# Transformer block: gated linear and latent attention, gated merge, squared-activation feed-forward

A Trainium2 kernel in Tile, and a series of changes to it. Each change is traced through the code, then its result is given.

The kernel takes 512 tokens of width 1024 through an input layer norm, a gated linear attention branch and a latent softmax attention branch, a gated merge, and a feed-forward part in four chunks. Most fp32 operands of products are split into a high and a low F32R part, and TensorE sums the partial products, usually three, in PSUM tiles of tags `mm` and `px`, four banks each. A single list `stream` holds the weight blocks in order of use; `pump` fetches and splits them ahead, and `weights` calls it before it returns a block. Heads, transposes and norms are Python generators that `tick` and `finish` advance between matmuls, so the traced program interleaves them. Recorded tile dependencies, slot releases per tag and `issue_after` edges order everything.

## The inputs

The reference program's inputs, by name, type and shape:

~~~text
x: float32 [1, 512, 1024]
positions: int32 [1, 512]
ln_in_g: float32 [1024]
ln_in_b: float32 [1024]
w_in: float32 [1, 1024, 5840]
w_gla_a2: float32 [1, 16, 512]
b_gla_a2: float32 [1, 512]
gla_norm_g: float32 [1, 1024]
w_o_gla: float32 [1, 1024, 1024]
q_a_norm_g: float32 [1, 384]
w_q_b: float32 [1, 384, 1536]
kv_a_norm_g: float32 [1, 256]
w_kv_b: float32 [1, 256, 2048]
w_o_mla: float32 [1, 1024, 1024]
b_gate: float32 [1, 2048]
w_out: float32 [1, 1024, 1024]
ln1_g: float32 [1, 1024]
ln1_b: float32 [1, 1024]
w_ff1: float32 [1, 1024, 4096]
w_ff2: float32 [1, 4096, 1024]
ln2_g: float32 [1, 1024]
ln2_b: float32 [1, 1024]
~~~

## The kernel

This version passes the check below. Parts that the changes do not touch are left out, as marked.

~~~python
import math
from contextlib import ExitStack
import numpy as np
import concourse.bass as bass
import concourse.tile as tile
from concourse import mybir
from concourse._compat import with_exitstack
F32 = mybir.dt.float32
F32R = mybir.dt.float32r
BF = mybir.dt.bfloat16
I32 = mybir.dt.int32
U8 = mybir.dt.uint8
AF = mybir.ActivationFunctionType
ALU = mybir.AluOpType
AX = mybir.AxisListType
P = 128
T = 512
D = 1024
NT = T // P
NK = D // P
LN_EPS = 1e-5
RMS_EPS = 1e-6
GH = 4
HV = 256
MH = 8
QR = 384
KVR = 256
NOPE = 128
ROPE = 64
HQ = NOPE + ROPE
DFF = 4 * D
ALPHA = 2.0 ** 0.25
C_Q, C_K, C_V, C_R, C_A, C_G = 0, 512, 1024, 2048, 3072, 3792
LAT = 720
LQ = 16
LKV = 400
LKR = 656
MAGIC = 12582912.0
# ... lines 39 to 41 left out
PI_F = float(np.nextafter(np.float32(math.pi), np.float32(0.0)))
LEVELS = (1, 2, 4, 8, 16, 32, 64)
PACK_A = P + 2 * NK
PACK_B = 3 + 2 + NK + GH + 2 * NK + 2 * NK + P + 32
@with_exitstack
def tile_hybrid_block(ctx: ExitStack, tc: tile.TileContext, I, out, dbg=None):
    nc = tc.nc
    dbg = dbg or {}
    consts = ctx.enter_context(tc.tile_pool(name="consts", bufs=1))
    pa = ctx.enter_context(tc.tile_pool(name="pa", bufs=32))
    pb = ctx.enter_context(tc.tile_pool(name="pb", bufs=22))
    sm = ctx.enter_context(tc.tile_pool(name="sm", bufs=4))
    pm = ctx.enter_context(tc.tile_pool(name="pm", bufs=4, space=bass.MemoryType.PSUM))
    px = ctx.enter_context(tc.tile_pool(name="px", bufs=4, space=bass.MemoryType.PSUM))
    pd = ctx.enter_context(tc.tile_pool(name="pd", bufs=1, space=bass.MemoryType.DRAM))
    uid = [0]
    def nm(s):
        uid[0] += 1
        return f"{s}_{uid[0]}"
    TAG_C = ('h0', 'qn', 'PT1', 'res', 'bc', 'T1', 'T2')
    TAG_W = {'wraw': 3, 'whi': 2, 'wlo': 2}
    def A(shape, dt=F32, n="a"):
        tag, bufs = ("C", 8) if n in TAG_C else (n, TAG_W[n]) if n in TAG_W else ("A", 24)
        return pa.tile(shape, dt, tag=tag, bufs=bufs, name=nm(n))
    def B(shape, dt=F32, n="b"):
        return pb.tile(shape, dt, tag="B", name=nm(n))
    def S(shape, dt=F32, n="s"):
        return sm.tile(shape, dt, tag=n, name=nm(n))
    def DR(shape, n):
        n = nm(n)
        return pd.tile(shape, F32, tag=n, name=n)
    def MM(n="mm"):
        return pm.tile([P, T], F32, tag="mm", name=nm(n))
    def PX(shape=(P, T), dt=F32, n="px"):
        return px.tile(list(shape), dt, tag="px", name=nm(n))
    def f(ap):
        return ap.bitcast(F32)
# ... lines 79 to 84 left out
    def bcast_row(name):
        t = A([P, D], F32, "bc")
        src = I[name]
        nc.scalar.dma_start(t, bass.AP(tensor=src.tensor, offset=src.offset, ap=[[0, P], [1, D]]))
        return t
    def split(src, hi, lo, scale=None):
        if scale is None:
            act(hi, src, AF.Copy)
            return vtt(lo, src, f(hi), op=ALU.subtract)
        else:
            act(hi, src, AF.Copy, scale=scale)
            return stt(lo, src, scale, f(hi), op0=ALU.mult, op1=ALU.subtract)
    ca = consts.tile([P, PACK_A], F32, name="ca")
    nc.scalar.dma_start(ca, I["c_pack_a"])
    xt = []
    def load_x(*tts):
        for tt in tts:
            t = A([P, D], F32, "x")
            for c in (slice(0, T), slice(T, D)) if tt == 0 else (slice(0, D),):
                nc.sync.dma_start(t[:, c], I["x"][tt * P:(tt + 1) * P, c])
            xt.append(t)
# ... lines 106 to 109 left out
    mhalf = consts.tile([P, 8], F32, name="mhalf")
    nc.vector.memset(mhalf, -0.5)
    identr = consts.tile([P, P], F32R, name="identr")
    identb = consts.tile([P, P], BF, name="identb")
    negb = consts.tile([P, P], BF, name="negb")
    stream = []
    st = {"dma": 0, "spl": 0, "gates": ()}
    DMA_AHEAD, SPLIT_AHEAD = 2, 1
    later = {}
    def plan(name, c0, n, k_lo=0, k_hi=None, heads=None, res=False, per=2):
        w = I[name]
        K = w.shape[0] // P
        k_hi = K if k_hi is None else k_hi
        idx = []
        for k0 in range(k_lo, k_hi, per):
            nk = min(per, k_hi - k0)
            if heads is None:
                src = w.rearrange("(k p) n -> p k n", p=P)
                dmas = [(slice(0, nk), src[:, k0:k0 + nk, c0:c0 + n], None)]
            else:
                hw, h0, nh = heads
                src = w.rearrange("(k p) (h c) -> p k h c", p=P, c=hw)
                cw = n // nh
                dmas = [(kk, src[:, k0 + kk, h0:h0 + nh, c0:c0 + cw], cw) for kk in range(nk)]
            idx.append(len(stream))
            stream.append({"dmas": dmas, "nk": nk, "n": n, "res": res})
        return {"idx": idx, "nk": k_hi - k_lo, "per": per}
    def fetch(n):
        while st["dma"] < min(len(stream), n):
# ... lines 139 to 148 left out
            e["raw"] = raw
    def pump(i):
        fetch(i + 1 + DMA_AHEAD)
        while st["spl"] < min(len(stream), i + 2 + SPLIT_AHEAD):
            e = stream[st["spl"]]
            if st["spl"] > i + e.get("ahead", SPLIT_AHEAD) and not e["res"]:
                break
            nk, n = e["nk"], e["n"]
            hi, lo = [A([P, nk, T * 2 // nk], F32R, w) for w in HOME["a" if e["res"] else e.get("home", "w")]]
            raw = e["src"]() if "src" in e else e.pop("raw")
            with ExitStack() as gates:
                for g in st["gates"]:
                    gates.enter_context(tc.issue_after(g.ins))
                st["ins"] = act(hi[:, :nk, :n], raw[:, :nk, :n], AF.Copy)
                st["lo"] = vtt(lo[:, :nk, :n], raw[:, :nk, :n], f(hi[:, :nk, :n]), op=ALU.subtract)
            st["gates"] = ()
            e["w"] = (hi, lo)
            if "post" in e:
                e["post"](raw)
            if "post2" in e:
                later[st["spl"] + 2] = lambda p=e["post2"], r=raw: p(r)
            later.pop(st["spl"], lambda: None)()
            st["spl"] += 1
    def weights(pl, k):
        per = pl["per"]
        i = pl["idx"][k // per]
        pump(i)
        hi, lo = stream[i]["w"]
        return hi[:, k % per, :], lo[:, k % per, :]
    active = []
    def spawn(g):
        active.append(g)
        return g
    def step(g):
        try:
            next(g)
        except StopIteration:
            active.remove(g)
    WID = [2]
    def tick(width):
        for g in list(active[:width or WID[0]]):
            step(g)
    def finish(*gs):
        while any(g in active for g in gs):
            for g in list(active):
                if g in gs:
                    step(g)
    def part(x, i, c):
        return x[i][:, c] if isinstance(x, tuple) else x[:, i, c]
    def gemm_fm(pl, xs, n, evac, width=None, toks=slice(0, T), accs=None, guard=None):
        na = n // P
        accs = accs or [MM() for _ in range(na)]
        for k in range(pl["nk"]):
            hi, lo = weights(pl, k)
            xh, xl = part(xs[k], 0, toks), part(xs[k], 1, toks)
            first, last = k == 0, k == pl["nk"] - 1
            for a in range(na):
                c = slice(a * P, (a + 1) * P)
                o = accs[a][:, toks]
                mm(o, hi[:, c], xh, start=first, stop=False)
                mm(o, hi[:, c], xl, start=False, stop=False)
                mm(o, lo[:, c], xh, start=False, stop=last)
            if not last:
                tick(width)
        if guard:
            guard()
        if evac is not None:
            for a in range(na):
                evac(a, accs[a])
                if a == na // 2 - 1:
                    pump(pl["idx"][-1] + 1)
        tick(width)
        return accs
    def gemm_tm(pls, xs, n, evac, width=None, tts=range(NT), guard=None, ks=None, accs=None, new=None, fine=False):
        accs = {} if accs is None else accs
        share = n <= 256 and len(pls) == 1 and len(tts) == NT
        nk = pls[0]["nk"]
        for k in ks or range(nk):
            ws = [weights(pl, k) for pl in pls]
            first, last = k == 0, k == nk - 1
            for tt in tts:
                c = slice(tt * P, (tt + 1) * P)
                xh, xl = xs[k][:, 0, c], xs[k][:, 1, c]
                for j, (hi, lo) in enumerate(ws):
                    if first:
                        if share and tt % 2:
                            accs[tt, j] = accs[tt - 1, j][:, 256:]
                        else:
                            accs[tt, j] = (new or MM)()
                    o = accs[tt, j][:, :n]
                    opens = first and not (share and tt % 2)
                    mm(o, xh, hi[:, :n], start=opens, stop=False, skip_group_check=share)
                    mm(o, xh, lo[:, :n], start=False, stop=False, skip_group_check=share)
                    mm(o, xl, hi[:, :n], start=False, stop=last, skip_group_check=share)
                if fine:
                    tick(width)
            if not last and not fine:
                tick(width)
        if evac is None:
            return accs
        if guard:
            guard()
        todo = [(tt, j) for tt in tts for j in range(len(pls))]
        for i, (tt, j) in enumerate(todo):
            evac(tt, j, accs[tt, j])
            if i == len(todo) // 2 - 1:
                pump(pls[-1]["idx"][-1] + 1)
        tick(width)
    HOMES = "wwrawarawawawa"
    half = LAT // 2
    PL = {}
# ... lines 260 to 266 left out
    def plan_qr(g):
        PL["qr", g] = plan("w_q_b", NOPE, 4 * ROPE, heads=(HQ, 4 * g, 4))
    for mb in range(2):
        PL["g", 0, mb] = plan("w_in", C_G + mb * T, T)
    WQ = {}
    HOME = {"w": ("whi", "wlo"), "r": ("wraw", "wraw"), "a": ("xh", "xl")}
    FMO = (("11", 0), ("21", 1), ("t1", 2), ("22", 5), ("t2", 3), ("t3", 6), ("t4", 4))
    HELD = (("21", "f1"),)
    UNITS = {"g1": ("w_in", C_G + D), "f1": ("w_ff1", 3 * D)}
    def plan_src(key, seq, homes):
        PL[key] = []
        for n, op in enumerate(seq):
            PL[key].append(len(stream))
            stream.append({"src": lambda q=(key, op): WQ[q], "nk": 2, "n": T, "res": False, "ahead": 2,
                           "home": homes[n % len(homes)]})
    def u_src(key, i, j, g):
        name, c0 = UNITS[key]
        src = I[name].rearrange("(k p) n -> p k n", p=P)
        c0 += j * T + g * 256
        return src[:, i:8:2, c0:c0 + 256]
    def u_sum(key, a, to, g, x, new=None):
        src = WQ[key, (a, g)]
        t = WQ[key, (to, g)] = src if new is None else new
        with tc.issue_after(st["lo"].ins):
            vtt(t, src, x, op=ALU.add)
    def plan_unit(key, ops=[op for op, _ in FMO]):
        for op in ops:
            for g in range(2):
                PL[key, op, g] = len(stream)
                e = {"nk": 4, "n": 256, "res": False}
                if op[0] != "t" and (op, key) not in HELD:
                    e["dmas"] = [(slice(0, 4), u_src(key, int(op[0]) - 1, int(op[1]) - 1, g), None)]
                else:
                    e["src"] = lambda q=(key, (op, g)): WQ[q]
                if op == "22":
                    e["post"] = lambda raw, q=(key, "t1", "t2", g): u_sum(*q, raw)
                    if key == "f1":
                        e["post2"] = lambda raw, q=(key, "12", "t3", g): u_sum(*q, raw)
                elif op == "t2":
                    e["post2" if key == "f1" else "post"] = lambda raw, q=(key, "t2", "t4", g): u_sum(*q, WQ[q[0], ("21", q[3])])
                stream.append(e)
    plan_unit("g1")
    plan_qr(0)
    PL["yg", 0] = plan("w_o_gla", 0, T)
    def plan_pair(pr):
        PL["qn", pr] = plan("w_q_b", 0, 2 * P, heads=(HQ, 2 * pr, 2))
        PL["kn", pr] = plan("w_kv_b", 0, 2 * P, heads=(2 * P, 2 * pr, 2))
        PL["mv", pr] = plan("w_kv_b", P, 2 * P, heads=(2 * P, 2 * pr, 2))
    plan_pair(0)
    plan_qr(1)
    PL["yg", 1] = plan("w_o_gla", T, T)
    plan_pair(1)
    plan_pair(2)
    plan_pair(3)
    for mb in range(2):
        PL["ym", mb] = plan("w_o_mla", mb * T, T)
    def plan_zip(key, specs):
        pls = [{"idx": [], "nk": 8, "per": 2} for _ in specs]
        for k0 in range(0, 8, 2):
            for j, (name, c0, kb, res) in enumerate(specs):
                pls[j]["idx"] += plan(name, c0, T, kb + k0, kb + k0 + 2, res=res)["idx"]
        PL[key] = pls
    plan_zip("out", [("w_out", 0, 0, True), ("w_out", T, 0, True)])
    FC = 4
    F1 = [((0, 4), (4, 2), (6, 2))] + [tuple((b, 2) for b in range(0, 8, 2))] * 2 + [()]
    WIN = (("11", 0, 0), ("21", 0, 1), ("11", 1, 0), ("21", 1, 1), ("T1", 0, 2), ("T1", 1, 2), ("T2", 0, 3), ("T2", 1, 3),
           ("T4", 0, 4), ("T4", 1, 4), ("22", 0, 5), ("22", 1, 5), ("T3", 0, 6), ("T3", 1, 6))
    fb = 0
    for ci in range(FC):
        nb = 8
        for b, w in F1[ci]:
            PL["f1", ci, b] = plan("w_ff1", (fb + b) * P, w * P, res=(ci == 0 and b == 0), per=8 // w)
        if ci < FC - 1:
            plan_src(("f2", ci), [(op, hf) for op, hf, _ in WIN], HOMES)
        else:
            plan_unit("f1")
            plan_zip("f2last", [("w_ff2", 0, fb, True), ("w_ff2", T, fb, True)])
        fb += nb
    def ln_rows(src, dst, mv, on_act=False):
        bst = S([P, 2, 6], F32, "bst")
        for j in range(2):
            nc.vector.bn_stats(bst[:, j, :], src[:, j * T:(j + 1) * T])
        nc.vector.bn_aggr(mv, bst)
        vts(mv[:, 1:2], mv[:, 1:2], LN_EPS, None, op0=ALU.add)
        gtt(mv[:, 1:2], mv[:, 1:2], mhalf[:, 0:1], op=ALU.pow)
        if on_act:
            nmr = S([P, 1], F32, "nmr")
            stt(nmr, mv[:, 0:1], -1.0, mv[:, 1:2], op0=ALU.mult, op1=ALU.mult)
            act(dst, src, AF.Identity, scale=mv[:, 1:2], bias=nmr)
        else:
            vts(dst, src, mv[:, 0:1], mv[:, 1:2], op0=ALU.subtract, op1=ALU.mult)
    def ln_transpose(rows, g, b, outs, hf, alt=False, n="h0"):
        tk = slice(hf * 256, (hf + 1) * 256)
        for k in range(NK):
            if len(outs) <= k:
                outs.append(A([P, 2, T], F32R, n) if n == "h0" else (B([P, T], F32R, n), B([P, T], F32R, n)))
            p = MM() if alt and k in (4, 5) else PX()
            for i in range(2):
                nc.tensor.transpose(p[:, i * P:(i + 1) * P], rows[2 * hf + i][:, k * P:(k + 1) * P], ident)
            tmp = B([P, 256], F32, "lnt")
            hi, lo = part(outs[k], 0, tk), part(outs[k], 1, tk)
            ha = act(hi, p[:, :256], AF.Identity, scale=g[:, k:k + 1], bias=b[:, k:k + 1])
            if alt and k % 2:
                act(tmp, p[:, :256], AF.Identity, scale=g[:, k:k + 1], bias=b[:, k:k + 1])
            else:
                vts(tmp, p[:, :256], g[:, k:k + 1], b[:, k:k + 1], op0=ALU.mult, op1=ALU.add)
            hd = vtt(lo, tmp, f(hi), op=ALU.subtract)
            if n == "h1":
                st["ln"] = (ha, hd)
            yield hd
    mvin = consts.tile([P, NT, 2], F32, name="mvin")
    hT = []
    def ln_in0():
        for tt in range(2):
            ln_rows(xt[tt], xt[tt], mvin[:, tt, :], on_act=tt == 0)
        yield from ln_transpose(xt, g_in, b_in, hT, 0, alt=True)
    pump(-1)
    last_in = list(ln_in0())[3]
    act(identr, ident, AF.Copy)
    act(identb, ident, AF.Copy)
    cb = consts.tile([P, PACK_B], F32, name="cb")
    nc.scalar.dma_start(cb, I["c_pack_b"])
    cut = np.cumsum([0, 3, 2, NK, GH, 2 * NK, NK, NK, P, 32]).tolist()
    qag, kvg, glg, bga, bgt, ln1g, ln1b, neg, invf = [cb[:, cut[i]:cut[i + 1]] for i in range(9)]
    posi = consts.tile([P, NT], I32, name="posi")
    nc.scalar.dma_start(posi, I["positions"].rearrange("(t p) -> p t", p=P))
    lmask = consts.tile([P, len(LEVELS), 64], U8, name="lmask")
    lmi = B([P, len(LEVELS), 64], I32, "lmi")
    nc.scalar.dma_start(lmi, I["c_lmask"])
    wa2 = B([80, T], F32, "wa2")
    nc.gpsimd.memset(wa2, 0.0)
    for i in range(3):
        nc.scalar.dma_start(wa2[32 * i:32 * i + 16, :], I["w_gla_a2"])
    hbg = consts.tile([P, 2 * NK], F32, name="hbg")
    cs2 = consts.tile([P, NT, ROPE], F32, name="cs2")
    sn2 = consts.tile([P, NT, ROPE], F32, name="sn2")
    def prep():
        with tc.issue_after(last_in.ins):
            vts(hbg, bgt, 0.5, None, op0=ALU.mult)
            nc.vector.tensor_copy(negb, neg)
            nc.vector.tensor_copy(lmask, lmi)
        posf = consts.tile([P, NT], F32, name="posf")
        with tc.issue_after(last_in.ins):
            nc.vector.tensor_copy(posf, posi)
        ang = B([P, NT, 32], F32, "ang")
        for tt in range(NT):
# ... lines 413 to 432 left out
        yield
    def rope(src, cs, sn, dst, tmp, tmp2):
        vtt(tmp, src, cs, op=ALU.mult)
        vtt(tmp2[..., 0:32], src[..., 32:64], sn[..., 0:32], op=ALU.mult)
        vtt(tmp2[..., 32:64], src[..., 0:32], sn[..., 32:64], op=ALU.mult)
        gtt(dst, tmp, tmp2, op=ALU.add)
    lat = [None] * NT
    def ev_lat(i):
        def e(a, j, ps):
            if lat[a] is None:
                lat[a] = A([P, LAT], F32, "lat")
            if (a + i) % 2 == 0:
                nc.vector.tensor_copy(lat[a][:, i * half:(i + 1) * half], ps[:, :half])
            else:
                act(lat[a][:, i * half:(i + 1) * half], ps[:, :half], AF.Copy)
        return e
    QK = [None] * GH
    def ev_q(a, ps):
        QK[a] = A([P, 2, T], F32, "qk")
        act(QK[a][:, 1, :], ps, AF.Copy, scale=P ** -0.5)
    def ev_k(a, ps):
        nc.vector.tensor_copy(QK[a][:, 0, :], ps)
    qlT, ckT, qld, ckd, GL, KKs = [], [], [], [], [], []
    aT = B([80, T], F32R, "aT")
    wa = B([80, T], F32R, "wa")
    def rms_T(c0, n, g, outs, rest):
        ss = S([P, NT], F32, "ss")
        for tt in range(NT):
# ... lines 461 to 518 left out
    def latents2():
# ... lines 520 to 536 left out
        KK = A([P, 2, T], F32R, "KK")
# ... lines 538 to 546 left out
        KKs.append(KK)
    def lr(t2, s):
        v = t2[:, 0, :]
        return bass.AP(tensor=v.tensor, offset=v.offset, ap=[v.ap[0], [2 * s, T // (2 * s)], [T + s, 2], [1, s]])
    def pairs(v, s):
        return v.rearrange("p (n two s) -> p n two s", two=2, s=s)
    Vh = [None] * GH
    Rg = [None] * GH
    ogT = [None] * NK
    def proj_v(hp, guard=None):
        hs = (2 * hp, 2 * hp + 1)
        def e(a, j, ps):
            for i, h in enumerate(hs):
                if Vh[h] is None:
                    Vh[h] = (A([P, NT, HV], F32R, "vh"), A([P, NT, HV], F32R, "vl"))
                split(ps[:, i * HV:(i + 1) * HV], Vh[h][0][:, a, :], Vh[h][1][:, a, :])
        gemm_tm([PL["v", hp]], hT, T, e, guard=guard)
    def proj_r(hp):
        hs = (2 * hp, 2 * hp + 1)
        def e(a, j, ps):
            th = B([P, T], F32, "th")
            act(th, ps, AF.Tanh, scale=0.5)
            for i, h in enumerate(hs):
                if Rg[h] is None:
                    Rg[h] = A([P, NT, HV], F32, "rg")
                stt(Rg[h][:, a, :], th[:, i * HV:(i + 1) * HV], 1.0, ps[:, i * HV:(i + 1) * HV],
                    op0=ALU.add, op1=ALU.mult)
        gemm_tm([PL["r", hp]], hT, T, e)
    SS = [None] * GH
    def rows(s):
        return P - s if s >= 32 else P
    def gla_levels(h):
# ... lines 579 to 583 left out
        SD = B([P, NT, P], F32, "SD")
        SDf = SD.rearrange("p t i -> p (t i)")
        s128 = s256 = None
        def advance(s):
            Rv, Pv = pairs(rp[:, 0, :], s), pairs(rp[:, 1, :], s)
            n = T // (2 * s)
            gtt(Rv[:, :, 0, :], Rv[:, :, 0, :], Pv[:, :, 1, s - 1:s].to_broadcast([P, n, s]), op=ALU.add)
            gtt(Pv[:, :, 1, :], Pv[:, :, 1, :], Pv[:, :, 0, s - 1:s].to_broadcast([P, n, s]), op=ALU.add)
        def vec(s):
            E = B([P, T], F32, "E")
            act(pairs(E, s), lr(rp, s), AF.Exp, scale=1.0 / 16.0)
            M = B([P, T], F32, "M")
# ... lines 596 to 632 left out
        M = vec(2)
# ... lines 634 to 641 left out
        while s < T:
# ... lines 643 to 659 left out
            if s < T:
                M = vec(s)
# ... lines 662 to 668 left out
    def gla_out(h):
# ... lines 670 to 672 left out
        def blk(j, i, w):
            if i == j:
                return sd[:, w, i, :]
            if j // 2 == i // 2:
                return s128[:, w, j // 2, :]
            return s256[:, w, j, (i - 2) * P:(i - 1) * P]
# ... lines 679 to 681 left out
        for i in range(NT):
            if i % 2 == 0:
                ps.append(PX())
            o = ps[i // 2][:, (i % 2) * HV:(i % 2 + 1) * HV]
            for j in range(i + 1):
                mm(o, blk(j, i, 0), vh[:, j, :], start=j == 0, stop=False)
                mm(o, blk(j, i, 0), vl[:, j, :], start=False, stop=False)
                mm(o, blk(j, i, 1), vh[:, j, :], start=False, stop=j == i)
            sq = B([P, HV], F32, "osq")
            act(sq, o, AF.Square, accum_out=ss[:, i:i + 1])
# ... lines 692 to 698 left out
        for i in range(NT):
            o = ps[i // 2][:, (i % 2) * HV:(i % 2 + 1) * HV]
            stt(og[i // 2][:, i % 2, :], o, rs[:, i:i + 1], Rg[h][:, i, :], op0=ALU.mult, op1=ALU.mult)
        yield
        for kk in range(2):
            k = 2 * h + kk
            p = PX()
            for tt in range(NT):
                nc.tensor.transpose(p[:, tt * P:(tt + 1) * P], og[tt // 2][:, tt % 2, kk * P:(kk + 1) * P], ident)
            yield
            o = A([P, 2, T], F32R, "ogT")
            split(p, o[:, 0, :], o[:, 1, :], scale=glg[:, k:k + 1])
            ogT[k] = o
    omT = [None] * MH
    STAG = 3
    QS = [None] * MH
    scale = HQ ** -0.5
    def mla_qr(g):
        qst = []
        def ev_qr(a, j, ps):
            src = ps[:, :4 * ROPE].rearrange("p (h c) -> p h c", c=ROPE)
            csb = cs2[:, a, None, :].to_broadcast([P, 4, ROPE])
            snb = sn2[:, a, None, :].to_broadcast([P, 4, ROPE])
            t1 = B([P, 4, ROPE], F32, "rt1")
            t2 = B([P, 4, ROPE], F32, "rt2")
            rope(src, csb, snb, t1, t1, t2)
            q2 = B([P, 4, 2, ROPE], F32R, "q2")
            split(t1, q2[:, :, 0, :], q2[:, :, 1, :], scale=scale)
            qst.append(q2)
        gemm_tm([PL["qr", g]], qlT, 4 * ROPE, ev_qr)
        def tr():
            for h in range(4):
                p = PX(dt=F32R)
                for tt in range(NT):
                    nc.tensor.transpose(p[:, tt * P:(tt + 1) * P], qst[tt][:, h].rearrange("p a b -> p (a b)"), identr)
                yield
                q = B([P, T], F32R, "QS")
                act(q, f(p), AF.Copy)
                QS[4 * g + h] = q
        return spawn(tr())
    def mla_pair(pr):
        vt = [None] * NT
        qn = [None] * 2
        kn = [None] * 2
        def ev_v(a, j, ps):
            t = B([P, 2, 256], F32R, "mv")
            split(ps[:, :256], t[:, 0, :], t[:, 1, :])
            vt[a] = t
        def ev_n(dst, sc):
            def e(a, ps):
                dst[a] = A([P, 2, T], F32R, "qn")
                split(ps, dst[a][:, 0, :], dst[a][:, 1, :], scale=sc)
            return e
        gemm_fm(PL["qn", pr], qlT, 256, ev_n(qn, scale))
        gemm_fm(PL["kn", pr], ckT, 256, ev_n(kn, None))
        return ([spawn(mla_head(2 * pr + a, a, qn[a], kn[a], vt)) for a in range(2)],
                lambda guard=None: gemm_tm([PL["mv", pr]], ckT, 256, ev_v, guard=guard))
    def mla_head(h, hl, qn, kn, vt):
        for _ in range((0 if h == MH - 1 else STAG) * hl):
            yield
        KK, qs = KKs[0], QS[h]
        Ps = []
        P02 = B([P, T], F32, "P02")
        for i in range(NT):
            n = P * (i + 1)
            nn = max(n, 2 * P)
            c = slice(i * P, (i + 1) * P)
            p = PX()
            o = p[:, :nn]
            mm(o, qn[:, 0, c], kn[:, 0, :nn], start=True, stop=False)
            mm(o, qn[:, 0, c], kn[:, 1, :nn], start=False, stop=False)
            mm(o, qn[:, 1, c], kn[:, 0, :nn], start=False, stop=False)
            mm(o, qs[:, c], KK[:, 0, :nn], start=False, stop=False)
            mm(o, qs[:, c], KK[:, 1, :nn], start=False, stop=False)
            mm(p[:, c], identb, negb, start=False, stop=True)
            mx = S([P, 1], F32, "mx")
            nc.vector.tensor_reduce(mx, p[:, :n], axis=AX.X, op=ALU.max, negate=True)
            Pm = P02[:, :P] if i == 0 else P02[:, P:] if i == 2 else B([P, T], F32, "Pm")
            sme = S([P, 1], F32, "sme")
            act(Pm[:, :n], p[:, :n], AF.Exp, bias=mx, accum_out=sme)
            nc.vector.reciprocal(sme, sme)
            vts(Pm[:, :n], Pm[:, :n], sme, None, op0=ALU.mult)
            Ps.append(Pm)
            if i != 0:
                yield
        PT = [A([P, 2, T], F32R, "PT0"), A([P, 2, T], F32R, "PT1"), B([P, 2, 256], F32R, "PT2")]
        plan_t = ([(i, 0, i) for i in range(4)], [(i - 1, 1, i) for i in range(1, 4)] + [(3, 3, 3)],
                  [(i - 2, 2, i) for i in range(2, 4)])
        for b, (pl, pt) in enumerate(zip(plan_t, PT)):
            n = len(pl) * P
            p = PX()
            for cc, j, i in pl:
                nc.tensor.transpose(p[:, cc * P:(cc + 1) * P], Ps[i][:, j * P:(j + 1) * P], ident)
            split(p[:, :n], pt[:, 0, :], pt[:, 1, :])
            if b != 1:
                yield
        PT0, PT1, PT2 = PT
        while vt[NT - 1] is None:
            yield
        o = PX()
        for j in range(NT):
            c = slice(hl * P, (hl + 1) * P)
            vh, vl = vt[j][:, 0, c], vt[j][:, 1, c]
            if j == 0:
                ph, pl, od = PT0[:, 0, :], PT0[:, 1, :], o
            elif j == 1:
                ph, pl, od = PT1[:, 0, :384], PT1[:, 1, :384], o[:, 128:]
            elif j == 2:
                ph, pl, od = PT2[:, 0, :], PT2[:, 1, :], o[:, 256:]
            else:
                ph, pl, od = PT1[:, 0, 384:], PT1[:, 1, 384:], o[:, 384:]
            mm(od, vh, ph, start=j == 0, stop=False)
            mm(od, vh, pl, start=False, stop=False)
            mm(od, vl, ph, start=False, stop=j == NT - 1)
        yield
        om = A([P, 2, T], F32R, "omT")
        st["om"] = split(o, om[:, 0, :], om[:, 1, :])
        omT[h] = om
    def ln_in1():
        for i in range(4):
# ... lines 819 to 822 left out
            yield
        with tc.issue_after(last_in.ins):
            for tt in (2, 3):
                ln_rows(xt[tt], xt[tt], mvin[:, tt, :])
        yield
        yield from ln_transpose(xt, g_in, b_in, hT, 1, alt=False)
    t_ln1 = spawn(ln_in1())
    t_prep = None
    for hf in range(2):
        if hf == 1:
            finish(t_ln1)
            t_prep = spawn(prep())
        for i in range(2):
            gemm_tm([PL["lat", i]], hT, half, ev_lat(i), tts=(2 * hf, 2 * hf + 1))
    t_lat = spawn(latents())
    gemm_fm(PL["q"], hT, T, ev_q)
    t_lat2 = spawn(latents2())
    gemm_fm(PL["k"], hT, T, ev_k)
    finish(t_prep, t_lat)
    lv = [False] * GH
    def lane_levels():
        for h in range(GH):
            yield from gla_levels(h)
            lv[h] = True
    def lane_out():
        for h in range(GH):
            yield from gla_out(h)
    t_lv, t_out = spawn(lane_levels()), spawn(lane_out())
    def levels_upto(h):
        while not lv[h]:
            step(t_lv)
# ... lines 854 to 860 left out
    def op_sums(srcs, new, ops):
        for p in range(4):
# ... lines 863 to 868 left out
            X = A([P, 4, 256], F32, "hx")
# ... lines 870 to 884 left out
    def u_load(key, op, dma=nc.sync.dma_start):
        for g in range(2):
            t = WQ[key, (op, g)] = A([P, 4, 256], F32, "wq")
            dma(t, u_src(key, *{"21": (1, 0)}.get(op, (0, 1)), g))
            if op[0] == "t":
                nc.gpsimd.dma_start(t, u_src(key, *{"t1": (0, 0), "t3": (1, 1)}[op], g), accum_op=ALU.add)
# ... lines 891 to 936 left out
    def gemm_unit(key, ops, evac, after=None):
        prod = unit(key, ops, evac, after)
        for op, _ in FMO:
            prod(op)
    gt = [None] * NK
    def gate(br, m, ps, tk):
        if gt[m] is None:
            gt[m] = A([P, 2, T], F32, "gt")
        act(gt[m][:, br, tk], ps, AF.Tanh, scale=0.5, bias=hbg[:, br * NK + m:br * NK + m + 1])
    def ev_gate(j, i, g, ps, _):
        for a in range(2):
            gate(1, 4 * j + 2 * g + a, ps[:, a * 256:(a + 1) * 256], slice(256 * i, 256 * i + 256))
    hops = []
    def h_sums():
        yield from op_sums(hT,
                           lambda: [[B([P, 2, 256], F32R, "sh") for _ in range(2)] for _ in range(2)], hops)
# ... lines 953 to 957 left out
    def after(op):
        if op == "11":
            u_load("g1", "t3")
            u_load("g1", "21")
        if op in ("t2", "t4"):
            for outs, rest in {"t2": ((qlT, qld),), "t4": ((ckT, ckd),)}[op]:
                for d in rest:
                    outs.append(A([P, 2, T], F32R, "latT"))
# ... lines 966 to 968 left out
    def y_gla(mb):
        def ev_y(a, ps):
            g = gt[mb * 4 + a]
            stt(g[:, 0, :], g[:, 0, :], 1.0, ps, op0=ALU.add, op1=ALU.mult)
        gemm_fm(PL["yg", mb], ogT, T, ev_y)
    mT = []
    def y_mla(mb, guard=None):
        def ev_y2(a, ps):
            g = gt[mb * 4 + a]
            stt(g[:, 1, :], g[:, 1, :], 1.0, ps, op0=ALU.add, op1=ALU.mult)
            vtt(g[:, 0, :], g[:, 0, :], g[:, 1, :], op=ALU.add)
            m = A([P, 2, T], F32R, "mT")
            st["om"] = split(g[:, 0, :], m[:, 0, :], m[:, 1, :], scale=0.5)
            mT.append(m)
        gemm_fm(PL["ym", mb], omT_lazy, T, ev_y2, guard=guard)
    class Lazy:
        def __getitem__(self, h):
            while omT[h] is None:
                tick(2)
            return omT[h]
    omT_lazy = Lazy()
    mla_qr(0)
    WID[0] = 2
    y_gla(0)
    WID[0] = 4
    t0, mv = mla_pair(0)
    mv()
    mla_qr(1)
    y_gla(1)
    t1, mv = mla_pair(1)
    mv(lambda: finish(*t0))
    t2, mv = mla_pair(2)
    mv(lambda: finish(*t1))
    t3, mv = mla_pair(3)
    mv(lambda: finish(*t2))
    y_mla(0)
    res = []
    def residual():
        for tt in range(NT):
            t = A([P, D], F32, "res")
            nc.sync.dma_start(t, I["x"][tt * P:(tt + 1) * P, :])
            res.append(t)
            yield
        bg, bb = bcast_row("ln_in_g"), bcast_row("ln_in_b")
        yield
        act(bg, bg, AF.Copy, scale=ALPHA)
        act(bb, bb, AF.Copy, scale=ALPHA)
        yield
        while len(mT) < NK:
            yield
        for tt in range(NT):
            t = res[tt]
            with tc.issue_after(st["om"].ins):
                stt(t, t, mvin[:, tt, 0:1], bg, op0=ALU.subtract, op1=ALU.mult)
                stt(t, t, mvin[:, tt, 1:2], bb, op0=ALU.mult, op1=ALU.add)
            yield
    def ev_res(a, j, ps):
        vtt(res[a][:, j * T:(j + 1) * T], ps, res[a][:, j * T:(j + 1) * T], op=ALU.add)
    acc01 = {}
    t_res = spawn(residual())
    def out_early():
        gemm_tm(PL["out"], mT, T, None, tts=(0, 1), ks=range(4), accs=acc01, new=PX)
    y_mla(1, out_early)
    h1T = []
    def ln1(hf):
        for tt in (2 * hf, 2 * hf + 1):
            mv = S([P, 2], F32, "mv")
            ln_rows(res[tt], res[tt], mv)
        yield
        for k, _ in enumerate(ln_transpose(res, ln1g, ln1b, h1T, hf, n="h1")):
            if k % 2:
                yield
    gemm_tm(PL["out"], mT, T, ev_res, tts=(0, 1), ks=range(4, NK), accs=acc01)
    finish(t_res)
    t_ln = spawn(ln1(0))
    gemm_tm(PL["out"], mT, T, ev_res, tts=(2, 3), fine=True)
    finish(t_ln)
    st["gates"] = st["ln"]
    t_ln = spawn(ln1(1))
    accs = gemm_fm(PL["f1", 0, 0], h1T, T, None, toks=slice(0, 256))
    finish(t_ln)
    def residual1():
        bg, bb = bcast_row("ln1_g"), bcast_row("ln1_b")
        yield
        with tc.issue_after(st["ln"][1].ins):
            vts(bg, bg, ALPHA, None, op0=ALU.mult)
            vts(bb, bb, ALPHA, None, op0=ALU.mult)
            vtt(res[0], res[0], bg, op=ALU.mult)
        yield
        for tt in range(NT):
            if tt:
                vtt(res[tt], res[tt], bg, op=ALU.mult)
            vtt(res[tt], res[tt], bb, op=ALU.add)
            yield
    def ln2(tt, bst=None):
        mv = S([P, 2], F32, "mv")
        r = res[tt]
        if bst is None:
            bst = S([P, 2, 6], F32, "bst")
            for j in range(2):
                nc.vector.bn_stats(bst[:, j, :], r[:, j * T:(j + 1) * T])
        nc.vector.bn_aggr(mv, bst)
        vts(mv[:, 1:2], mv[:, 1:2], LN_EPS, None, op0=ALU.add)
        gtt(mv[:, 1:2], mv[:, 1:2], mhalf[:, 0:1], op=ALU.pow)
        for j in range(2):
            c = slice(j * T, (j + 1) * T)
            stt(r[:, c], r[:, c], mv[:, 0:1], bg[:, c], op0=ALU.subtract, op1=ALU.mult)
            stt(r[:, c], r[:, c], mv[:, 1:2], bb[:, c], op0=ALU.mult, op1=ALU.add)
            nc.sync.dma_start(out[tt * P:(tt + 1) * P, c], r[:, c])
        yield
    def win_load(ci):
        w2 = I["w_ff2"].rearrange("(k p) n -> p k n", p=P)
        for op, i, j in (("12", 0, 1), ("11", 0, 0), ("22", 1, 1), ("21", 1, 0)):
            for hf in range(2):
                t = A([P, 2, T], F32, "wq")
                k0 = 8 * ci + 4 * hf + i
                nc.gpsimd.dma_start(t, w2[:, k0:k0 + 3:2, j * T:(j + 1) * T])
                WQ[("f2", ci), (op, hf)] = t
    def win_sums(ci):
        def held(*a, **kw):
            with ExitStack() as gates:
                if "ev" in st:
                    gates.enter_context(tc.issue_after(st["ev"].ins))
                vtt(*a, **kw)
        for hf in range(2):
            q12 = WQ.pop((("f2", ci), ("12", hf)))
            t1 = WQ[("f2", ci), ("T1", hf)] = A([P, 2, T], F32, "T1")
            held(t1, q12, WQ[("f2", ci), ("11", hf)], op=ALU.subtract)
            yield
            held(q12, WQ[("f2", ci), ("22", hf)], q12, op=ALU.subtract)
            WQ[("f2", ci), ("T3", hf)] = q12
            yield
            t2 = WQ[("f2", ci), ("T2", hf)] = A([P, 2, T], F32, "T2")
            held(t2, q12, WQ[("f2", ci), ("11", hf)], op=ALU.add)
            yield
    def win_hid(R, ops):
        a11, a12, a21, a22 = R[:, 0, :256], R[:, 1, :256], R[:, 0, 256:], R[:, 1, 256:]
        X = A([P, 4, 256], F32, "hx")
        vtt(X[:, 0], a21, a22, op=ALU.add)
        vtt(X[:, 1], X[:, 0], a11, op=ALU.subtract)
        yield
        vtt(X[:, 2], a12, X[:, 1], op=ALU.subtract)
        vtt(X[:, 3], a11, a21, op=ALU.subtract)
        yield
        xh, xl = A([P, 4, 256], F32R, "xh"), A([P, 4, 256], F32R, "xl")
        split(X, xh, xl)
        yield
# ... lines 1116 to 1167 left out
        def __init__(self, ts, j, g, a):
            self.ts, self.j, self.g, self.a = ts, j, g, a
        def __getitem__(self, ix):
            _, w, c = ix
            i, t0 = divmod(c.start, 256)
            while (self.j, i, self.g) not in self.ts:
                tick(4)
            return self.ts[self.j, i, self.g][:, w, self.a, t0:t0 + P]
    hops, t_h1 = [], []
    def h1_new():
        t = [A([P, 2, 2, 256], F32R, "sh1") for _ in range(2)]
        return [(x[:, 0], x[:, 1]) for x in t]
    def h1_sums():
        yield from op_sums(h1T, h1_new, hops)
    WT = {}
    U0, U1, U2, U3 = 10, 9, 9, 11
    for ci in range(FC):
# ... lines 1185 to 1189 left out
        def ev_h(a, ps):
# ... lines 1191 to 1195 left out
            R = ops["R"]
# ... lines 1197 to 1202 left out
        for b, w in F1[ci]:
# ... lines 1204 to 1208 left out
            if win and b == 0:
                t_ws = spawn(win_sums(ci))
        if ci == 0:
            finish(t_r1)
        if win:
            finish(t_ws)
            for hf in range(2):
                WT[ci, hf] = (WQ[("f2", ci), ("T2", hf)], WQ[("f2", ci), ("21", hf)])
            win_f2(ci, hid)
        else:
            hts = {}
            def ev_u(j, i, g, ps, sb):
                def later():
# ... lines 1222 to 1226 left out
                    act(r, r, AF.Square)
                    act(hh[:, 0], r.rearrange("p (a c) -> p a c", a=2), AF.Copy)
                    yield
                    vtt(hh[:, 1], r.rearrange("p (a c) -> p a c", a=2), f(hh[:, 0]), op=ALU.subtract)
                    hts[j, i, g] = hh
                spawn(later())
            rows = []
            def after1(op):
                if op == "11":
                    u_load("f1", "12")
                if op == "t2":
                    rows.extend(bcast_row(n) for n in ("ln2_g", "ln2_b"))
            gemm_unit("f1", hops, ev_u, after1)
            bg, bb = rows
            hid = [Halves(hts, j, g, a) for j in range(2) for g in range(2) for a in range(2)]
            gemm_tm(PL["f2last"], hid, T, ev_res, tts=(0, 1))
            spawn(ln2(0))
            spawn(ln2(1))
            gemm_tm(PL["f2last"], hid, T, ev_res, tts=(2,))
            spawn(ln2(2))
            tt, r, bst = 3, res[3], S([P, 4, 6], F32, "bst4")
            for c0, n in ((0, T), (T, 256), (T + 256, 256)):
                acc = MM()[:, :n]
                ws = slice(c0 % T, c0 % T + n)
                for k in range(nb):
                    hi, lo = weights(PL["f2last"][c0 // T], k)
                    xh, xl = hid[k][:, 0, tt * P:], hid[k][:, 1, tt * P:]
                    mm(acc, xh, hi[:, ws], start=k == 0, stop=False)
                    mm(acc, xh, lo[:, ws], start=False, stop=False)
                    mm(acc, xl, hi[:, ws], start=False, stop=k == nb - 1)
                    tick(None)
                vtt(r[:, c0:c0 + n], acc, r[:, c0:c0 + n], op=ALU.add)
                for j in range(c0 // 256, (c0 + n) // 256):
                    nc.vector.bn_stats(bst[:, j, :], r[:, j * 256:(j + 1) * 256])
            finish(spawn(ln2(3, bst)))
_FLAT = {
    'x': (T, D), 'positions': (T,), 'ln_in_g': (D,), 'ln_in_b': (D,), 'w_in': (D, 5840), 'w_gla_a2': (16, 512),
    'w_o_gla': (D, D), 'w_q_b': (QR, MH * HQ), 'w_kv_b': (KVR, MH * 256), 'w_o_mla': (D, D), 'w_out': (D, D),
    'ln1_g': (D,), 'ln1_b': (D,), 'w_ff1': (D, DFF), 'w_ff2': (DFF, D), 'ln2_g': (D,), 'ln2_b': (D,),
}
def _host(inputs):
    arrays = {n: np.ascontiguousarray(np.asarray(inputs[n]).reshape(s)) for n, s in _FLAT.items()}
    def cols(name):
        return np.asarray(inputs[name]).reshape(-1, P).T
    e = np.arange(0, ROPE, 2, dtype=np.float32) / np.float32(ROPE)
    invf = (np.float32(1.0) / np.power(np.float32(10000.0), e)).astype(np.float32)
    i = np.arange(P)
# ... lines 1274 to 1285 left out
def kernel(**inputs):
# ... lines 1287 to 1291 left out
    for name, a in _host(inputs).items():
        arrays[f"in_{name}_dram"] = a
        aps[name] = nc.dram_tensor(f"in_{name}_dram", a.shape, mybir.dt.from_np(a.dtype), kind="ExternalInput").ap()
    o = nc.dram_tensor("out_0_dram", (T, D), F32, kind="ExternalOutput").ap()
    with _tile.TileContext(nc, schedule_with_timeline_sim=True) as tc:
        tile_hybrid_block(tc, aps, o)
    r = _run(nc, [arrays], core_ids=[0])
    return r.results[0]["out_0_dram"].reshape(1, T, D)
~~~

## The check

Each version is built for the chip and then run in the instruction-level simulator with its race detector on. The run must end, and the outputs must be finite and agree with the reference within bounds. A version can fail by a data race (a PSUM bank conflict among them), a semaphore race, a deadlock, NaN or inf, wrong values, a read of memory that it has not written, or a refusal by the build. The simulator fills memory that was never written with NaN and refuses most reads of bytes that still belong to an earlier tile. Tile gives a tile its slot at its first write; tiles of one tag take their slots in the order in which the code first writes them, while other ready work may be reordered; a deadlock over slots is found when the kernel is built.

## Change 1, to the kernel above

This one passes the check and is taken as given; some later changes start from it.

~~~diff
--- before.py
+++ after.py
@@ -351,8 +351,11 @@
         gtt(mv[:, 1:2], mv[:, 1:2], mhalf[:, 0:1], op=ALU.pow)
         if on_act:
             nmr = S([P, 1], F32, "nmr")
-            stt(nmr, mv[:, 0:1], -1.0, mv[:, 1:2], op0=ALU.mult, op1=ALU.mult)
-            act(dst, src, AF.Identity, scale=mv[:, 1:2], bias=nmr)
+            end = stt(nmr, mv[:, 0:1], -1.0, mv[:, 1:2], op0=ALU.mult, op1=ALU.mult)
+            for j in range(2):
+                c = slice(j * T, (j + 1) * T)
+                act(dst[:, c], src[:, c], AF.Identity, scale=mv[:, 1:2], bias=nmr)
+            return end
         else:
             vts(dst, src, mv[:, 0:1], mv[:, 1:2], op0=ALU.subtract, op1=ALU.mult)
     def ln_transpose(rows, g, b, outs, hf, alt=False, n="h0"):
@@ -719,9 +722,12 @@
             src = ps[:, :4 * ROPE].rearrange("p (h c) -> p h c", c=ROPE)
             csb = cs2[:, a, None, :].to_broadcast([P, 4, ROPE])
             snb = sn2[:, a, None, :].to_broadcast([P, 4, ROPE])
+            if a == 0:
+                pump(PL["qr", g]["idx"][-1] + 1)
             t1 = B([P, 4, ROPE], F32, "rt1")
             t2 = B([P, 4, ROPE], F32, "rt2")
-            rope(src, csb, snb, t1, t1, t2)
+            with tc.issue_after(st["lo"].ins):
+                rope(src, csb, snb, t1, t1, t2)
             q2 = B([P, 4, 2, ROPE], F32R, "q2")
             split(t1, q2[:, :, 0, :], q2[:, :, 1, :], scale=scale)
             qst.append(q2)
@@ -1060,7 +1066,7 @@
                 vtt(res[tt], res[tt], bg, op=ALU.mult)
             vtt(res[tt], res[tt], bb, op=ALU.add)
             yield
-    def ln2(tt, bst=None):
+    def ln2(tt, bst=None, end=None):
         mv = S([P, 2], F32, "mv")
         r = res[tt]
         if bst is None:
@@ -1070,9 +1076,11 @@
         nc.vector.bn_aggr(mv, bst)
         vts(mv[:, 1:2], mv[:, 1:2], LN_EPS, None, op0=ALU.add)
         gtt(mv[:, 1:2], mv[:, 1:2], mhalf[:, 0:1], op=ALU.pow)
+        w = T if end is None else D - 256
+        for src, c in ((r[:, :w], slice(0, w)), (r[:, w:] if end is None else end, slice(w, D))):
+            stt(r[:, c], src, mv[:, 0:1], bg[:, c], op0=ALU.subtract, op1=ALU.mult)
         for j in range(2):
             c = slice(j * T, (j + 1) * T)
-            stt(r[:, c], r[:, c], mv[:, 0:1], bg[:, c], op0=ALU.subtract, op1=ALU.mult)
             stt(r[:, c], r[:, c], mv[:, 1:2], bb[:, c], op0=ALU.mult, op1=ALU.add)
             nc.sync.dma_start(out[tt * P:(tt + 1) * P, c], r[:, c])
         yield
@@ -1245,20 +1253,26 @@
             gemm_tm(PL["f2last"], hid, T, ev_res, tts=(2,))
             spawn(ln2(2))
             tt, r, bst = 3, res[3], S([P, 4, 6], F32, "bst4")
+            end = PX()[:, :256]
+            with tc.issue_after(st["ins"].ins):
+                act(end, r[:, D - 256:], AF.Copy)
             for c0, n in ((0, T), (T, 256), (T + 256, 256)):
-                acc = MM()[:, :n]
+                last = c0 > T
+                acc = end if last else MM()[:, :n]
                 ws = slice(c0 % T, c0 % T + n)
                 for k in range(nb):
                     hi, lo = weights(PL["f2last"][c0 // T], k)
                     xh, xl = hid[k][:, 0, tt * P:], hid[k][:, 1, tt * P:]
-                    mm(acc, xh, hi[:, ws], start=k == 0, stop=False)
-                    mm(acc, xh, lo[:, ws], start=False, stop=False)
-                    mm(acc, xl, hi[:, ws], start=False, stop=k == nb - 1)
+                    mm(acc, xh, hi[:, ws], start=k == 0 and not last, stop=False, skip_group_check=last)
+                    mm(acc, xh, lo[:, ws], start=False, stop=False, skip_group_check=last)
+                    mm(acc, xl, hi[:, ws], start=False, stop=k == nb - 1, skip_group_check=last)
                     tick(None)
-                vtt(r[:, c0:c0 + n], acc, r[:, c0:c0 + n], op=ALU.add)
-                for j in range(c0 // 256, (c0 + n) // 256):
-                    nc.vector.bn_stats(bst[:, j, :], r[:, j * 256:(j + 1) * 256])
-            finish(spawn(ln2(3, bst)))
+                if not last:
+                    vtt(r[:, c0:c0 + n], acc, r[:, c0:c0 + n], op=ALU.add)
+                    acc = r[:, c0:c0 + n]
+                for j in range(n // 256):
+                    nc.vector.bn_stats(bst[:, c0 // 256 + j, :], acc[:, j * 256:(j + 1) * 256])
+            finish(spawn(ln2(3, bst, end)))
 _FLAT = {
     'x': (T, D), 'positions': (T,), 'ln_in_g': (D,), 'ln_in_b': (D,), 'w_in': (D, 5840), 'w_gla_a2': (16, 512),
     'w_o_gla': (D, D), 'w_q_b': (QR, MH * HQ), 'w_kv_b': (KVR, MH * 256), 'w_o_mla': (D, D), 'w_out': (D, D),
~~~

## Change 2, on top of change 1

~~~diff
--- before.py
+++ after.py
@@ -380,8 +380,9 @@
     mvin = consts.tile([P, NT, 2], F32, name="mvin")
     hT = []
     def ln_in0():
-        for tt in range(2):
-            ln_rows(xt[tt], xt[tt], mvin[:, tt, :], on_act=tt == 0)
+        end = ln_rows(xt[0], xt[0], mvin[:, 0, :], on_act=True)
+        with tc.issue_after(end.ins):
+            ln_rows(xt[1], xt[1], mvin[:, 1, :])
         yield from ln_transpose(xt, g_in, b_in, hT, 0, alt=True)
     pump(-1)
     last_in = list(ln_in0())[3]
@@ -767,15 +768,14 @@
         P02 = B([P, T], F32, "P02")
         for i in range(NT):
             n = P * (i + 1)
-            nn = max(n, 2 * P)
             c = slice(i * P, (i + 1) * P)
             p = PX()
-            o = p[:, :nn]
-            mm(o, qn[:, 0, c], kn[:, 0, :nn], start=True, stop=False)
-            mm(o, qn[:, 0, c], kn[:, 1, :nn], start=False, stop=False)
-            mm(o, qn[:, 1, c], kn[:, 0, :nn], start=False, stop=False)
-            mm(o, qs[:, c], KK[:, 0, :nn], start=False, stop=False)
-            mm(o, qs[:, c], KK[:, 1, :nn], start=False, stop=False)
+            o = p[:, :n]
+            mm(o, qn[:, 0, c], kn[:, 0, :n], start=True, stop=False)
+            mm(o, qn[:, 0, c], kn[:, 1, :n], start=False, stop=False)
+            mm(o, qn[:, 1, c], kn[:, 0, :n], start=False, stop=False)
+            mm(o, qs[:, c], KK[:, 0, :n], start=False, stop=False)
+            mm(o, qs[:, c], KK[:, 1, :n], start=False, stop=False)
             mm(p[:, c], identb, negb, start=False, stop=True)
             mx = S([P, 1], F32, "mx")
             nc.vector.tensor_reduce(mx, p[:, :n], axis=AX.X, op=ALU.max, negate=True)
@@ -1064,7 +1064,7 @@
         for tt in range(NT):
             if tt:
                 vtt(res[tt], res[tt], bg, op=ALU.mult)
-            vtt(res[tt], res[tt], bb, op=ALU.add)
+            nc.gpsimd.dma_start(res[tt], bb, accum_op=ALU.add)
             yield
     def ln2(tt, bst=None, end=None):
         mv = S([P, 2], F32, "mv")
~~~

The change queues the second row block's normalisation behind `end`, narrows the score matmuls in `mla_head` to `n` columns, and adds `bb` to `res[tt]` by an accumulating DMA. Two things are to be checked: whether each accumulating DMA runs after the multiply by `bg` and before the next access of `res[tt]`, and whether every column of `p` that is read at `i == 0` is written.

In `residual1`, each `res[tt]` is multiplied by `bg` on VectorE, and `nc.gpsimd.dma_start(res[tt], bb, accum_op=ALU.add)` is traced where the VectorE add stood, before the same `yield`. The DMA writes the tile that `vtt` wrote and reads the `bb` that `vts(bb, bb, ALPHA, ...)` wrote, so the recorded dependencies make it wait for both. Later accesses of `res[tt]` are traced after it and wait for its completion. That wait is what the Trainium skill's page "DMA: Bandwidth & Descriptors" requires around an accumulating DMA, and it assigns accumulation to GpSimd. All operands are F32, and the four DMAs write four different tiles. The value remains `res * bg + bb`.

At `i == 0`, `n` is 128 and `c` is columns 0 to 127. Five products and the mask matmul write exactly these; `tensor_reduce` and `Exp` read `p[:, :n]`, the same 128. For `i` of 1 to 3, `n` is 256, 384 and 512, equal to the old `nn`.

The edge behind `end.ins` points to an earlier instruction that needs nothing from `xt[1]`, so it closes no circle.

Verdict: it passes the check.

Result: the version passed the check.

## Change 3, on top of change 1

~~~diff
--- before.py
+++ after.py
@@ -311,7 +311,8 @@
     def plan_pair(pr):
         PL["qn", pr] = plan("w_q_b", 0, 2 * P, heads=(HQ, 2 * pr, 2))
         PL["kn", pr] = plan("w_kv_b", 0, 2 * P, heads=(2 * P, 2 * pr, 2))
-        PL["mv", pr] = plan("w_kv_b", P, 2 * P, heads=(2 * P, 2 * pr, 2))
+        if pr % 2 == 0:
+            PL["mv", pr // 2] = plan("w_kv_b", P, 4 * P, heads=(2 * P, 2 * pr, 4))
     plan_pair(0)
     plan_qr(1)
     PL["yg", 1] = plan("w_o_gla", T, T)
@@ -380,8 +381,9 @@
     mvin = consts.tile([P, NT, 2], F32, name="mvin")
     hT = []
     def ln_in0():
-        for tt in range(2):
-            ln_rows(xt[tt], xt[tt], mvin[:, tt, :], on_act=tt == 0)
+        end = ln_rows(xt[0], xt[0], mvin[:, 0, :], on_act=True)
+        with tc.issue_after(end.ins):
+            ln_rows(xt[1], xt[1], mvin[:, 1, :])
         yield from ln_transpose(xt, g_in, b_in, hT, 0, alt=True)
     pump(-1)
     last_in = list(ln_in0())[3]
@@ -742,13 +744,16 @@
                 act(q, f(p), AF.Copy)
                 QS[4 * g + h] = q
         return spawn(tr())
+    VT = {}
     def mla_pair(pr):
-        vt = [None] * NT
+        if pr % 2 == 0:
+            VT[pr // 2] = [None] * NT
+        vt = VT[pr // 2]
         qn = [None] * 2
         kn = [None] * 2
         def ev_v(a, j, ps):
-            t = B([P, 2, 256], F32R, "mv")
-            split(ps[:, :256], t[:, 0, :], t[:, 1, :])
+            t = (B([P, T], F32R, "mv"), B([P, T], F32R, "mv"))
+            split(ps, *t)
             vt[a] = t
         def ev_n(dst, sc):
             def e(a, ps):
@@ -757,9 +762,9 @@
             return e
         gemm_fm(PL["qn", pr], qlT, 256, ev_n(qn, scale))
         gemm_fm(PL["kn", pr], ckT, 256, ev_n(kn, None))
-        return ([spawn(mla_head(2 * pr + a, a, qn[a], kn[a], vt)) for a in range(2)],
-                lambda guard=None: gemm_tm([PL["mv", pr]], ckT, 256, ev_v, guard=guard))
-    def mla_head(h, hl, qn, kn, vt):
+        return ([spawn(mla_head(2 * pr + a, a, qn[a], kn[a], vt, pr % 2)) for a in range(2)],
+                lambda guard=None: gemm_tm([PL["mv", pr // 2]], ckT, T, ev_v, guard=guard))
+    def mla_head(h, hl, qn, kn, vt, odd):
         for _ in range((0 if h == MH - 1 else STAG) * hl):
             yield
         KK, qs = KKs[0], QS[h]
@@ -803,8 +808,8 @@
             yield
         o = PX()
         for j in range(NT):
-            c = slice(hl * P, (hl + 1) * P)
-            vh, vl = vt[j][:, 0, c], vt[j][:, 1, c]
+            c = slice((2 * odd + hl) * P, (2 * odd + hl + 1) * P)
+            vh, vl = vt[j][0][:, c], vt[j][1][:, c]
             if j == 0:
                 ph, pl, od = PT0[:, 0, :], PT0[:, 1, :], o
             elif j == 1:
@@ -1001,12 +1006,12 @@
     mv()
     mla_qr(1)
     y_gla(1)
-    t1, mv = mla_pair(1)
-    mv(lambda: finish(*t0))
+    t1, _ = mla_pair(1)
+    finish(*t0)
     t2, mv = mla_pair(2)
     mv(lambda: finish(*t1))
-    t3, mv = mla_pair(3)
-    mv(lambda: finish(*t2))
+    t3, _ = mla_pair(3)
+    finish(*t2)
     y_mla(0)
     res = []
     def residual():
~~~

The change computes V for two head pairs in one `gemm_tm` of `T` columns, keeps it in `VT` as eight `mv` tiles, and queues the second input normalisation behind `end`. Two things are to be checked: whether tag `B`'s 22 slots suffice while the `mv` tiles live across two pairs, and whether the column slice `c` in `mla_head` picks its own head's V for both values of `odd`.

`ev_v` writes two `[P, T]` tiles for each of four token blocks, so eight `mv` tiles live from `mv()` until heads 2 and 3 have read them. In that span tag `B` is fullest in the evacuation of `mla_qr(1)`, four ticks after heads 0 and 1 were spawned. Head 0 then holds `P02` and two `Pm`; head 1, three steps behind, holds `P02` and one `Pm`. `QS[0]` is spent and three `QS` remain: 8 + 3 + 2 + 3 = 16. The fourth block adds three `q2`, `rt1` and `rt2`, which makes 21 of 22. The next eight `mv` tiles are written only after `finish(*t1)` has traced the last reads of the first eight. Tag `C`, eight slots, reaches seven at the end of `mla_pair(2)`: four new `qn` tiles, the two of head 3 and `PT1` of head 2.

The plans with `heads=(2 * P, 2 * pr, 4)` hold heads 0 to 3 and 4 to 7, 128 columns each, in all 512. `c` starts at 0 or 128 for `odd` 0 and at 256 or 384 for `odd` 1, so each head reads its own V.

The edge behind `end.ins` points backwards to an instruction that needs nothing from `xt[1]`.

Verdict: it passes the check.

Result: the version passed the check.

## Change 4, on top of change 2

~~~diff
--- before.py
+++ after.py
@@ -723,12 +723,9 @@
             src = ps[:, :4 * ROPE].rearrange("p (h c) -> p h c", c=ROPE)
             csb = cs2[:, a, None, :].to_broadcast([P, 4, ROPE])
             snb = sn2[:, a, None, :].to_broadcast([P, 4, ROPE])
-            if a == 0:
-                pump(PL["qr", g]["idx"][-1] + 1)
             t1 = B([P, 4, ROPE], F32, "rt1")
             t2 = B([P, 4, ROPE], F32, "rt2")
-            with tc.issue_after(st["lo"].ins):
-                rope(src, csb, snb, t1, t1, t2)
+            rope(src, csb, snb, t1, t1, t2)
             q2 = B([P, 4, 2, ROPE], F32R, "q2")
             split(t1, q2[:, :, 0, :], q2[:, :, 1, :], scale=scale)
             qst.append(q2)
~~~

The change removes from `ev_qr` the early `pump` and the `issue_after` block that queued `rope` behind `st["lo"]`. Two things are to be checked: whether the stream entries after `PL["qr", g]` are still fetched and split before use by the remaining `pump` calls without a deadlock over slots, and whether data dependencies alone order `rope`'s accesses of `ps`, `t1` and `t2` correctly.

Let q be `PL["qr", g]["idx"][-1]`. `weights` called `pump(q)` at the last `k`, which splits entries through q + 1. `gemm_tm` itself calls `pump(pls[-1]["idx"][-1] + 1)` after the second of four evacuations, the same argument as the removed call, so q + 2 is now split two row blocks later. All matmuls of the `qr` product are traced by then, so the tiles of q are spent; q + 1 and q + 2 fill the two `whi` and two `wlo` slots exactly. Each entry of the next plan, `PL["yg", g]`, is still reached by `weights`, which runs `pump(i)` before it reads `stream[i]["w"]`.

In `rope`, two `vtt` read `ps` after the matmuls and write the halves of `t2`; another writes `t1`. `gtt` reads both and overwrites `t1` element by element, and `split` reads `t1` after that. The `vtt` steps read what the matmuls wrote, and `gtt` and `split` each read what the step before wrote, so the recorded dependencies give each its wait. The dropped `issue_after` added only an issue order on `st["lo"]`'s engine and carried no data of `ps`, `t1` or `t2`.

Verdict: it passes the check.

Result: the version passed the check.

## Change 5, on top of change 2

~~~diff
--- before.py
+++ after.py
@@ -1076,11 +1076,9 @@
         nc.vector.bn_aggr(mv, bst)
         vts(mv[:, 1:2], mv[:, 1:2], LN_EPS, None, op0=ALU.add)
         gtt(mv[:, 1:2], mv[:, 1:2], mhalf[:, 0:1], op=ALU.pow)
-        w = T if end is None else D - 256
-        for src, c in ((r[:, :w], slice(0, w)), (r[:, w:] if end is None else end, slice(w, D))):
-            stt(r[:, c], src, mv[:, 0:1], bg[:, c], op0=ALU.subtract, op1=ALU.mult)
         for j in range(2):
             c = slice(j * T, (j + 1) * T)
+            stt(r[:, c], r[:, c], mv[:, 0:1], bg[:, c], op0=ALU.subtract, op1=ALU.mult)
             stt(r[:, c], r[:, c], mv[:, 1:2], bb[:, c], op0=ALU.mult, op1=ALU.add)
             nc.sync.dma_start(out[tt * P:(tt + 1) * P, c], r[:, c])
         yield
~~~

The change makes `ln2` subtract the mean and multiply by `bg` from `r` in two halves for every row block, while the parameter `end` remains but is no longer read. Two things are to be checked: whether `r[:, D - 256:]` holds the finished sum when `ln2(3, bst, end)` reads it, and whether the statistics in `bst` describe the same values that `ln2` normalises.

`r[:, D - 256:]` is columns 768 to 1023 of `res[3]`, the rows 384 to 511 of the output. `act(end, r[:, D - 256:], AF.Copy)` copies its state before the last feed-forward chunk into `end`. In the third round `c0` is 768, so `last` is true, `acc` is `end`, and eight trips of `k` add the chunk's product in PSUM. `if not last:` skips the `vtt` that stores into `r`. The finished sum exists in `end` alone.

`ln2(3, bst, end)` now runs `stt(r[:, c], r[:, c], mv[:, 0:1], bg[:, c], ...)` with `c` of 512 to 1023. It takes columns 768 to 1023 from `r`, without the product of `ci` 3, and nothing in `ln2` reads `end`.

The statistics differ from that: `bst[:, 3, :]` comes from `acc`, which is `end`, while entries 0 to 2 come from `r[:, :768]`, finished by `vtt`. Mean and variance describe the finished row, but its last quarter is normalised from unfinished values. Every byte read is written and ordered, so 128 rows by 256 columns come out finite and wrong.

Verdict: it gives wrong values.

Result: the version gave wrong values.

~~~text
output 0 (1, 512, 1024): relative error 1.055e-01 (under 2e-2 is asked for); farthest at (0, 508, 878): -13.322732925415039 for 33.071807861328125
~~~

## Change 6, on top of change 3

~~~diff
--- before.py
+++ after.py
@@ -311,8 +311,7 @@
     def plan_pair(pr):
         PL["qn", pr] = plan("w_q_b", 0, 2 * P, heads=(HQ, 2 * pr, 2))
         PL["kn", pr] = plan("w_kv_b", 0, 2 * P, heads=(2 * P, 2 * pr, 2))
-        if pr % 2 == 0:
-            PL["mv", pr // 2] = plan("w_kv_b", P, 4 * P, heads=(2 * P, 2 * pr, 4))
+        PL["mv", pr] = plan("w_kv_b", P, 2 * P, heads=(2 * P, 2 * pr, 2))
     plan_pair(0)
     plan_qr(1)
     PL["yg", 1] = plan("w_o_gla", T, T)
~~~

The change plans the V weights once per pair again, with 256 columns for two heads, and leaves `mla_pair` and its `gemm_tm` of `T` columns as they were. Two things are to be checked: whether all `T` columns of the `hi` and `lo` tiles that this `gemm_tm` reads are written, and whether `PL["mv", pr // 2]` names the weights of the heads that `mla_head` slices.

`plan("w_kv_b", P, 2 * P, heads=(2 * P, 2 * pr, 2))` makes an entry with `nk` of 2 and `n` of 256. `pump` takes `hi` and `lo` as tiles of `[P, 2, 512]` from tags `whi` and `wlo`, two slots each, and writes only `hi[:, :2, :256]` and `lo[:, :2, :256]`. `mla_pair` still calls `gemm_tm([PL["mv", pr // 2]], ckT, T, ev_v, guard=guard)`, so its `n` is 512.

The first `mv()` belongs to pair 0. At `k` 0, `mm(o, xh, hi[:, :n], start=opens, ...)` streams `hi[:, 0, 0:512]`. Columns 256 to 511 lie inside the tile, so the build has no bound to refuse, but no instruction wrote them for this tile. Their bytes still belong to an earlier `whi` tile of that slot, and the simulator refuses the read. On a chip, heads 2 and 3 would get stale weights.

The naming is a second fault: for `pr` 2, `PL["mv", 1]` now holds heads 2 and 3 instead of 4 to 7. That product comes two pairs later, so the `whi` read of pair 0 stops the run first.

Verdict: it reads memory that it has not written, or goes out of bounds.

Result: the version read memory that it had not written, or went out of bounds.

~~~text
RuntimeError: Attempt to read data for sbuf tensor whi_635_3399 (id: 506) accessed memory that's potentially conflicting with
  - whi_619_3295 (line 65, id: 492)
~~~

## Change 7, on top of change 3

~~~diff
--- before.py
+++ after.py
@@ -752,8 +752,8 @@
         qn = [None] * 2
         kn = [None] * 2
         def ev_v(a, j, ps):
-            t = (B([P, T], F32R, "mv"), B([P, T], F32R, "mv"))
-            split(ps, *t)
+            t = A([P, 2, T], F32R, "mv")
+            split(ps, t[:, 0, :], t[:, 1, :])
             vt[a] = t
         def ev_n(dst, sc):
             def e(a, ps):
@@ -809,7 +809,7 @@
         o = PX()
         for j in range(NT):
             c = slice((2 * odd + hl) * P, (2 * odd + hl + 1) * P)
-            vh, vl = vt[j][0][:, c], vt[j][1][:, c]
+            vh, vl = vt[j][:, 0, c], vt[j][:, 1, c]
             if j == 0:
                 ph, pl, od = PT0[:, 0, :], PT0[:, 1, :], o
             elif j == 1:
~~~

The change stores each token block's V as one `[P, 2, T]` tile from `A` instead of two `[P, T]` tiles from `B`, and adapts the indexing in `mla_head`. Two things are to be checked: whether the 24 slots of tag `A` hold four `mv` tiles across two pairs beside the other live tiles without deadlock, and whether `vh` and `vl` still select the same head's high and low parts.

Name `mv` is in neither `TAG_C` nor `TAG_W`, so `A` puts it in tag `A`, 24 slots. When `mv()` of pair 0 evacuates, four groups still have later readers: `KK`, 1; `gt`, 8, for `y_mla`; `latT`, 3 for `qlT` and 2 for `ckT`, for `mla_pair(1)`; `ogT`, 8, for `y_gla(1)`. That is 22. Two `mv` tiles make 24, and the third waits.

The earliest release is `ogT[0]`, after `y_gla(1)` has multiplied it into all four of its accumulators. The V product took all four `mm` slots; token blocks 0 and 1 are evacuated, but blocks 2 and 3 keep theirs until the third and fourth `mv` are written. `mla_qr(1)`, traced in between, shares two slots among its four blocks and gives them back after evacuating into tag `B`. `y_gla(1)` therefore gets two accumulators, and its third waits for an `mm` slot. So `mv` waits for `ogT[0]`, `ogT[0]` for that accumulator, and the accumulator for `mv`: the circle is closed.

The indexing is consistent: `split` fills `t[:, 0, :]` and `t[:, 1, :]`, and `vt[j][:, 0, c]` and `vt[j][:, 1, c]` read the same head's parts. It cannot help, because the build finds no order.

Verdict: it deadlocks.

Result: the version deadlocked.

~~~text
DeadlockException: Deadlock detected!
Tile mv_662_3500 (needed by I-3501, InstActivation from kernel.py::92) is waiting for a slot of tag 'A' of pool 'pa' (bufs=24); all of that tag's slots are held by KK_203_1085, gt_463_2365, gt_464_2367, gt_468_2375, gt_469_2377, gt_516_2617, gt_517_2619, gt_521_2627, gt_522_2629, latT_566_2979, latT_567_2981, latT_568_2983, latT_579_3112, latT_580_3114, mv_657_3488, mv_658_3491, ogT_318_1670, ogT_328_1710, ogT_376_1957, ogT_381_1989, ogT_460_2342, ogT_473_2391, ogT_526_2642, ogT_528_2650.
Tile whi_726_3764 (needed by I-3766, InstActivation from kernel.py::162) is waiting for a slot of tag 'whi' of pool 'pa' (bufs=2); all of that tag's slots are held by whi_686_3599, whi_689_3617.
[cut]
~~~
